# A change to a kernel

A Trainium2 kernel in Tile. Each change is traced through the code before it is run; then its result is given, and at the end why.

## The inputs

From the reference program:

~~~python
D_MODEL = 1024
BATCH = 1
SEQ = 128
DEPTH = 2
DEC_BATCH = 1
DEC_SEQ = 512
PAST_LEN = 128
GRID_W = 64
N_AH_LAYERS = (DEPTH + 1) // 2
N_ML_LAYERS = DEPTH // 2
A_HEADS = 4
A_KV_HEADS = 2
A_GROUP = A_HEADS // A_KV_HEADS
A_HEAD_DIM = 128
A_Q = A_HEADS * A_HEAD_DIM
A_KV = A_KV_HEADS * A_HEAD_DIM
Q_BLOCK = 128
ROPE_THETA = 10000.0
HY_CH = D_MODEL // 2
HY_BANDS = 8
HY_EMB = 1 + 2 * HY_BANDS
HY_W = 64
HY_TARGET = 1e-2
HY_FAST_PCT = 0.3
HY_SLOW_PCT = 1.5
HY_MAX_DECAY = math.log(HY_TARGET) / HY_FAST_PCT
HY_MIN_DECAY = math.log(HY_TARGET) / HY_SLOW_PCT
AH_IN = A_Q + 2 * A_KV + 3 * HY_CH
AH_OUT = A_Q + HY_CH
ML_HEADS = 8
ML_HEAD_DIM = D_MODEL // ML_HEADS
ML_W = ML_HEADS * ML_HEAD_DIM
ML_IN = 4 * ML_W + 4 * ML_HEADS
ML_CHUNK = 64
D_FF = 2816
NORM_EPS = 1e-6
NEG_BIG = -1e30
kernel_name = 'hybrid_diffusion_step'
~~~

The reference program's inputs, by name, type and shape:

~~~text
x_prompt: float32 [1, 128, 1024]
x_sample: float32 [1, 512, 1024]
cache_attn_k: float32 [1, 1, 128, 2, 128]
cache_attn_v: float32 [1, 1, 128, 2, 128]
state_mlstm_C: float32 [1, 1, 2, 8, 128, 128]
state_mlstm_n: float32 [1, 1, 2, 8, 128]
state_mlstm_m: float32 [1, 1, 2, 8]
c: float32 [1, 1024]
c_ctx: float32 [1024]
w_mod: float32 [2, 1024, 6144]
b_mod: float32 [2, 6144]
norm_mix_pre: float32 [2, 1024]
norm_mix_post: float32 [2, 1024]
norm_ffn_pre: float32 [2, 1024]
norm_ffn_post: float32 [2, 1024]
ffn_w_up: float32 [2, 1024, 5632]
ffn_conv_w: float32 [2, 3, 5632]
ffn_conv_b: float32 [2, 5632]
ffn_w_down: float32 [2, 2816, 1024]
ah_w_in: float32 [1, 1024, 2560]
ah_w_out: float32 [1, 1024, 1024]
attn_q_norm: float32 [1, 128]
attn_k_norm: float32 [1, 128]
hy_conv_w: float32 [1, 3, 1536]
hy_conv_b: float32 [1, 1536]
hy_w1: float32 [1, 17, 64]
hy_b1: float32 [1, 64]
hy_w2: float32 [1, 64, 64]
hy_b2: float32 [1, 64]
hy_w3: float32 [1, 64, 1024]
hy_b3: float32 [1, 1024]
hy_sin_freq: float32 [1, 2, 64]
hy_skip: float32 [1, 512]
ml_w_in: float32 [1, 1024, 4128]
ml_b_gates: float32 [1, 32]
ml_conv_w: float32 [1, 3, 2048]
ml_conv_b: float32 [1, 2048]
ml_head_norm: float32 [1, 1024]
ml_w_out: float32 [1, 1024, 1024]
~~~

## The kernel

This version passes the check below. Parts that the changes do not touch are left out, as marked.

~~~python
import math
from contextlib import ExitStack
import numpy as np
import concourse.bass as bass
import concourse.tile as tile
from concourse import mybir
from concourse._compat import with_exitstack
F32 = mybir.dt.float32
FR = mybir.dt.float32r
I32 = mybir.dt.int32
AF = mybir.ActivationFunctionType
ALU = mybir.AluOpType
AX = mybir.AxisListType
P = 128
D = 1024
KT = D // P
LS, LP = 512, 128
T = LS + LP
NTT = T // P
# ... lines 20 to 22 left out
HALVES = ((0, 1, 2), (3, 4))
# ... lines 24 to 27 left out
HC = 512
HE = 17
HW = 64
# ... lines 31 to 35 left out
for _name, _w in (
    ("g_mix0", 8), ("g_ffn0", 8), ("g_mix1", 8), ("g_ffn1", 8),
    ("fw0", 132), ("fb0", 44), ("fw1", 132), ("fb1", 44),
    ("hw", 36), ("hb", 12), ("hskip", 4),
    ("mw", 48), ("mb", 16), ("mnorm", 8), ("gb", 1), ("m0", 1),
    ("c", 16), ("hf0", 1), ("hb1", 1), ("hf1", 1), ("hb2", 1),
    ("idst", 40), ("comb", 2), ("bm0", 48), ("bm1", 48),
):
    VEC[_name] = (_n, _n + _w)
    _n += _w
NV = _n
def bc(ap, shape):
# ... lines 48 to 53 stand in the diff
        self.last = {}
        self.sides = []
        self.ready = set()
        self.cap = {"mm": 3, "aux": 2}
        self.slots = {k: [0.0] * n for k, n in self.cap.items()}
        self.fin = 0.0
        self.cold = 4500.0
        self.after = None
    @property
    def clock(self):
# ... lines 64 to 75 left out
    def avail(self, aps):
        t = 0.0
        for ap in aps:
            nm, bl = self.blocks(ap)
            w = self.wrote.get(nm)
            if w:
                t = max([t] + [w[q] for q in bl if q in w])
        return t
    def issue(self, eng, cost, outs, ins, lat=0.0):
        t = max(self.t[eng], self.avail(ins) + self.LAT)
        for o in outs + [i for i in ins if str(i.space) == bass.MemoryType.PSUM]:
            x = self.last.get(o.name)
            if x is not None and x[1] != eng:
# ... lines 89 to 101 left out
                w[q] = f
        for o in list(outs) + list(ins):
            x = self.last.get(o.name)
            if x is None or x[0] < f:
                self.last[o.name] = (f, eng)
# ... lines 107 to 116 stand in the diff
    def step(self, s):
        keep, self.fin = self.fin, 0.0
        s[2] = ()
        try:
            d = next(s[1])
        except StopIteration:
            self.sides = [x for x in self.sides if x is not s]
            self.fin = keep
            return
        s[0] = max(self.fin, s[0])
        if self.after is not None:
            s[0], self.after = max(self.clock, self.after), None
        if isinstance(d, (list, str)):
            s[2] = d
        elif d is not None:
            s[0] = self.clock + d
        self.fin = keep
    def pump(self):
        while True:
# ... lines 136 to 146 left out
        assert w is not None, [(x[1].__name__, x[2]) for x in self.sides]
        self.step(self.sides[n])
    def until(self, t):
        self.pump()
        while True:
            w, n = self.first()
            if w is None or w >= max(t, self.clock):
                return
            self.step(self.sides[n])
    def need(self, keys):
        for k in keys:
            while k not in self.ready:
                self.advance()
# ... lines 160 to 171 left out
    def gave(self, kind, ap):
        self.slots[kind].append(self.last[ap.name][0])
class Lane:
    def __init__(self, od, engine, key):
        self.od, self.engine, self.key = od, engine, key
# ... lines 177 to 190 left out
    def __getattr__(self, op):
        f = getattr(self.engine, op)
        def call(*args, **kw):
# ... lines 194 to 211 left out
            self.od.issue(self.key, self.cost(op, outs, ins), outs, ins)
            LOG.append((r.ins.name, self.key, self.od.t[self.key]))
# ... lines 214 to 217 left out
class Task:
    def __init__(self, run, src=None, prep=None, hold=False, keys=()):
        self.run, self.src, self.prep, self.hold, self.keys = run, src, prep, hold, keys
        self.w = None
class Bunch:
    def __init__(self, nc, od):
        self.tensor = nc.tensor
        self.vector, self.scalar = Lane(od, nc.vector, "DVE"), Lane(od, nc.scalar, "ACT")
        self.gpsimd, self.sync = Lane(od, nc.gpsimd, "POOL"), Lane(od, nc.sync, "SP")
@with_exitstack
def hybrid_step(ctx: ExitStack, tc: tile.TileContext, A: dict, O: dict):
    od = Order()
    nc = Bunch(tc.nc, od)
# ... lines 231 to 239 stand in the diff
    def const(shape, name, src=None, dt=F32):
        t = cst.tile(shape, dt, tag=name, name=name)
        if src is not None:
            nc.sync.dma_start(t, src)
        return t
    def page(name, dt=F32):
        return pp.tile([P, 648], dt, tag="pg", name=name)
    def row(name, dt=F32):
        return rp.tile([P, D], dt, tag="row", name=name)
    def small(name, n, dt=F32):
        return sp.tile([P, 8], dt, tag="sm", name=name)[:, :n]
    def mm(name):
        t = mmp.tile([P, 1024], F32, tag="mm", name=name)
        od.got("mm", t)
        return t
    def aux(name):
        t = auxp.tile([P, 512], F32, tag="aux", name=name)
        od.got("aux", t)
        return t
    def MM(out, lhsT, rhs, start=True, stop=True):
        r = nc.tensor.matmul(out, lhsT, rhs, start=start, stop=stop)
        n = 1
        for d in rhs.shape[1:]:
            n *= d
        t = max(107.0, n / 2.4 + 2.5)
        t = t if rhs.dtype == FR else max(214.0, 4 * n / 2.4 + 5.0)
        od.issue("PE", t, [out], [lhsT, rhs], 100.0)
        LOG.append((r.ins.name, "PE", od.t["PE"]))
    def TR(out, in_, idn=None):
        r = nc.tensor.transpose(out, in_, ident if idn is None else idn)
        od.issue("PE", 107.0, [out], [in_], 100.0)
        LOG.append((r.ins.name, "PE", od.t["PE"]))
# ... lines 272 to 275 left out
    def V(name, i=0, n=1, p0=0, p1=P):
        o = VEC[name][0]
        return vec[p0:p1, o + i : o + i + n]
    def split(h, l, src):
        nc.scalar.copy(h, src)
        nc.vector.tensor_tensor(l, src, h.bitcast(F32), op=ALU.subtract)
    def rsqrt(ss, n, scale, name, eps=EPS):
        v, y, a = small(name + "v", n), small(name + "y", n), small(name + "a", n)
        nc.vector.tensor_scalar(v, ss, scale, eps, op0=ALU.mult, op1=ALU.add)
        nc.vector.tensor_scalar(a.bitcast(I32), v.bitcast(I32), 1, None, op0=ALU.logical_shift_right)
        nc.vector.tensor_scalar(y.bitcast(I32), a.bitcast(I32), -1, RSQ, op0=ALU.mult, op1=ALU.add)
        for _ in range(3):
# ... lines 288 to 291 left out
    SPLIT3 = ((0, 0), (1, 0), (0, 1))
    def mm3(out, lhs, rhs, first=True, last=True):
# ... lines 294 to 305 left out
    def fm_task(src, act, name, evac, needs=()):
        def run(w):
            od.need(needs)
            od.take("mm")
            ps = mm(name)
            yield from fm_part(ps, w, act, 0)
            yield from fm_part(ps, w, act, 1)
            evac(ps[:, P : P + T])
            od.gave("mm", ps)
        return Task(run, src)
    def fm_head(specs, act, needs_a, needs_b):
        st = [None] * len(specs)
        def early(n):
            def run(w):
                od.need(needs_a)
                od.take("mm")
                st[n] = (mm(specs[n][1]), w)
                yield from fm_part(st[n][0], w, act, 0)
            return Task(run, specs[n][0], hold=True)
        def late(n):
            def run(_):
                od.need(needs_b)
                ps, w = st[n]
                yield from fm_part(ps, w, act, 1)
                specs[n][2](ps[:, P : P + T])
                od.gave("mm", ps)
                release()
            return Task(run)
# ... lines 334 to 358 stand in the diff
        w = lambda t: V(wname, t * nm + m)
        nc.scalar.activation(z[:, 0:T], ps, AF.Identity, bias=V(bname, m), scale=w(1))
        for a, b in ((0, LS), (LS, T)):
            nc.vector.scalar_tensor_tensor(
# ... lines 363 to 366 left out
    cs = const([P, KT, 4], "cs", dt=FR)
    sc = const([P, 16], "sc")
    nc.scalar.activation(sc, V("c", 0, 16), AF.Tanh, scale=0.5)
    nc.vector.scalar_tensor_tensor(sc, sc, 1.0, V("c", 0, 16), op0=ALU.add, op1=ALU.mult)
    nc.vector.tensor_scalar(sc, sc, 0.5, None, op0=ALU.mult)
    split(cs[:, :, 0:4:2], cs[:, :, 1:4:2], sc.rearrange("p (k s) -> p k s", s=2))
    mods = {}
    def mod_shift(l, s, pt, bias):
        m = const([P, KT, 2], f"mod_{l}{s}")
# ... lines 376 to 378 left out
        src = m if bias else pt3
# ... lines 380 to 385 left out
        mods[l, s] = m
        od.ready.add(("mod", l, s))
    def mod_early(l, s):
        st = {}
        def finish():
            r = st["r"]
            yield
            yield "aux"
            pt = aux(f"modt{l}{s}")
            for k in range(KT):
                MM(pt[:, 2 * k : 2 * k + 2], r[0:5, k * P : (k + 1) * P], V("comb", 0, 2, 0, 5))
            mod_shift(l, s, pt, False)
        def make(n, k):
            def run(w):
                if k == 0:
                    od.take("aux")
                    st["acc"] = aux(f"mod{l}{s}{n}")
                acc = st["acc"]
                od.until(od.avail(w))
                for j in range(2):
                    for q in range(2):
                        MM(acc[0:4, :], cs[:, 2 * k + j, :], w[q][:, j * 512 : j * 512 + 512],
                           k == 0 and j == 0 and q == 0, k == 3 and j == 1 and q == 1)
                if k == 3:
                    if n == 0:
                        st["r"] = row(f"modr{l}{s}")
                        nc.sync.dma_start(st["r"][4:5, :], A["b_mod"][l : l + 1, s * D : (s + 1) * D])
                    nc.scalar.copy(st["r"][0:4, n * 512 : n * 512 + 512], acc[0:4, :])
                    od.gave("aux", acc)
                    if n == 1:
                        od.spawn(finish())
                yield
# ... lines 418 to 425 stand in the diff
                yield "aux"
                pt = aux(f"modt{l}{s}")
                for k in range(KT):
                    for g in range(2):
                        MM(pt[:, 2 * k + g : 2 * k + g + 1], acc[g][:, k * P : (k + 1) * P], ones[:, 0:1])
                mod_shift(l, s, pt, True)
                return
            gain = row(f"modn{l}{s}")
            src = A["post_mix" if s == 2 else "post_ffn"][l : l + 1, :]
            nc.sync.dma_start(gain, src.broadcast_to([P, D]))
            for g in range(2):
                t = row(f"gate{l}{s}{g}")
                nc.sync.dma_start(t[0:1, :], A["b_mod"][l : l + 1, s * D : (s + 1) * D])
                for n in range(2):
                    c = slice(n * 512, n * 512 + 512)
                    yield "aux"
                    pb = aux(f"modb{l}{s}{g}{n}")
                    MM(pb, ones, acc[g][:, c], True, False)
                    MM(pb, ones[0:1, :], t[0:1, c], False, True)
                    nc.vector.tensor_tensor(t[:, c], pb, gain[:, c], op=ALU.mult)
# ... lines 446 to 480 stand in the diff
            else:
                nc.scalar.mul(xn[i], xs[i], r[:, j : j + 1])
        yield [("mod", l, s), ("mod", l, s + 1)]
        sh, gs = mods[l, s], mods[l, s + 1]
        for i in tiles:
            g = 0 if i < 4 else 1
            tk = slice(i * P, (i + 1) * P)
            od.side_after(xn[i])
            for b in range(2):
                yield "aux"
                ps = aux(f"{name}t{i}{b}")
                for q in range(4):
                    k = 4 * b + q
                    TR(ps[:, q * P : (q + 1) * P], xn[i][:, k * P : (k + 1) * P])
                y = page(f"{name}y{i}{b}")
                for q in range(4):
                    k = 4 * b + q
                    t = slice(q * P, (q + 1) * P)
                    nc.vector.tensor_scalar(y[:, t], ps[:, t], gs[:, k, g : g + 1], sh[:, k, g : g + 1],
                                            op0=ALU.mult, op1=ALU.add)
                od.gave("aux", ps)
                for q in range(4):
                    k = 4 * b + q
                    split(act[k][0][:, tk], act[k][1][:, tk], y[:, q * P : (q + 1) * P])
                yield 0
            od.ready.add((key, l, i))
    def boundary(pss, tiles, l, s, xs, nxt, name, key):
# ... lines 508 to 516 stand in the diff
        yield
# ... lines 518 to 534 stand in the diff
    C3 = pi2 - C1 - C2
    PIB = float(np.nextafter(np.float32(np.pi), np.float32(0)))
    def sin_arg(ps, fname, bname, name):
        x = page(name + "x")[:HW, :T]
        k = page(name + "k")[:HW, :T]
        nc.vector.tensor_scalar(x, ps, V(bname, 0, 1, 0, HW), V(fname, 0, 1, 0, HW), op0=ALU.add, op1=ALU.mult)
# ... lines 541 to 546 left out
    def block(b):
        if b == 4:
            return slice(LS, T)
        t0 = (b // 2) + 2 * P * (b % 2)
        return slice(t0, t0 + 2 * P - 1, 2)
    hy = {}
# ... lines 553 to 573 stand in the diff
        src, wt = z[:HE], w[:HE, 0:HW]
        for n, (fn, bn) in enumerate((("hf0", "hb1"), ("hf1", "hb2"))):
            yield "mm"
            ps = mm(f"hyp{n}")
            MM(ps[:HW, 0:512], wt, src[:, 0:512])
            MM(ps[:HW, 512:T], wt, src[:, 512:T])
            x = sin_arg(ps[:HW, 0:T], fn, bn, f"hys{n}")
            od.gave("mm", ps)
            h = page(f"hyh{n}")
            nc.scalar.activation(h[:HW, :T], x, AF.Sin)
            src, wt = h[:HW], w[:HW, HW : 2 * HW]
# ... lines 585 to 587 left out
        c = slice(0, HC)
# ... lines 589 to 609 left out
        for ft in range(2):
            gc, gs = row(f"gc{ft}"), row(f"gs{ft}")
            yield from forward(ft, hs, hd, c, gc, gs, f"g{ft}")
            G.append((gc, gs))
        gp = row("gp")
        yield "mm"
        ps = mm("gpp")
        for q, s_ in enumerate((hs[4], hd[4])):
            MM(ps[:, q * 512 : q * 512 + 512], hy["dfp"][:, q * P : (q + 1) * P], s_[:, c])
        nc.scalar.copy(gp, ps)
        od.gave("mm", ps)
        hy["G"], hy["gp"] = G, gp
        od.ready.add("G")
    vx, vt, yv, mix = {}, {}, {}, {}
    def gated_value(i, z1, zv):
        vx[i] = page(f"vx{i}")
        nc.vector.tensor_tensor(vx[i][:, 0:T], z1[:, 0:T], zv[:, 0:T], op=ALU.mult)
        if not vt:
# ... lines 628 to 640 stand in the diff
        for q in range(2):
            nc.sync.dma_start(hy["dfi"][q], A["idft_s"][q])
        hy["dip"] = page("dip")
        nc.sync.dma_start(hy["dip"][:, 0:256], A["idft_p"])
# ... lines 645 to 677 stand in the diff
            nc.gpsimd.tensor_tensor(tq, vp[:, 512:1024], gp[:, v : v + 512], op=ALU.mult)
            nc.vector.tensor_tensor(yp[n], yp[n], tq, op=op)
        yield
        pend = None
        for hf in range(2):
            cols = slice(hf * 256, hf * 256 + 256)
            ab = [page(f"ab{hf}{q}")[:, 0:512] for q in range(4)]
            for ft in range(2):
                C, S = page(f"vc{ft}{hf}")[:, 0:512], page(f"vs{ft}{hf}")[:, 0:512]
                yield from forward(ft, vt, vt, cols, C, S, f"v{ft}{hf}")
# ... lines 688 to 696 left out
                a, b = slice(0, 256), slice(256, 512)
                o = slice(ft * 256, ft * 256 + 256)
                nc.vector.tensor_tensor(ab[0][:, o], m1[:, a], m1[:, b], op=ALU.add)
                nc.vector.tensor_tensor(ab[2][:, o], m1[:, a], m1[:, b], op=ALU.subtract)
                nc.vector.tensor_tensor(ab[1][:, o], C[:, a], C[:, b], op=ALU.subtract)
                nc.vector.tensor_tensor(ab[3][:, o], C[:, a], C[:, b], op=ALU.add)
                yield
            if hf == 0:
# ... lines 705 to 712 stand in the diff
        nc.gpsimd.tensor_tensor(vx[i][:, 0:T], z[:, 0:T], vx[i][:, 0:T], op=ALU.mult)
        mix[4 + i] = vx[i]
        od.ready.add(("mix", 4 + i))
    at = {}
    def attn_setup():
        at["rope"] = page("rope")[:, 0:512].rearrange("p (i a b) -> p i a b", i=4, a=2)
        nc.sync.dma_start(at["rope"], A["rope"])
        at["qkg"] = row("qkg")[:, 0:768].rearrange("p (a b) -> p a b", a=6)
        nc.sync.dma_start(at["qkg"], A["qk_gain"])
        at["T"] = [page(f"qkT{h}") for h in range(NH + 2)]
        at["kc"] = const([P, 2 * P], "kc", A["cache_kT"])
        at["vv"] = [page(f"vv{i}") for i in range(3)]
        at["v"] = [at["vv"][i // 2][:, (i % 2) * 256 : (i % 2) * 256 + 256] for i in range(6)]
        nc.sync.dma_start(at["v"][5], A["cache_v"])
# ... lines 727 to 732 stand in the diff
        ss = small(f"qss{i}", 6)
        nc.vector.tensor_reduce(ss, n3, axis=AX.X, op=ALU.add)
        r = rsqrt(ss, 6, 1.0 / DH, f"qn{i}")
        nc.vector.tensor_tensor(n3, six(ps[:, 0:768]), bc(r.unsqueeze(2), [P, 6, P]), op=ALU.mult)
        if i == 4:
            nc.sync.dma_start(O["new_v"], at["v"][i])
        od.gave("mm", ps)
        yield
        nc.vector.tensor_tensor(n3, n3, at["qkg"], op=ALU.mult)
        if i == 4:
            nc.sync.dma_start(O["new_k"], sq[:, 512:768])
        else:
            t = six(page(f"qrt{i}")[:, 0:384])
            u = six(page(f"qru{i}")[:, 0:384])
            c = bc(at["rope"][:, i, 0, :].unsqueeze(1), [P, 6, 64])
            s = bc(at["rope"][:, i, 1, :].unsqueeze(1), [P, 6, 64])
# ... lines 749 to 769 left out
    def scores(kv, i, a):
        h, nm = 2 * kv + a, f"{2 * kv + a}{i}"
        tk = slice(i * P, (i + 1) * P)
        nk = 5 if i < 4 else 1
        ps = mm(f"s{nm}")
# ... lines 775 to 788 left out
    def attend():
        units = [(kv, i, a) for kv in range(2) for i in range(NTT) for a in range(2)]
        pth, seen = {}, {}
        def transposed(u, p):
            kv, i, a = u
            nk = 5 if i < 4 else 1
            pt = mm(f"pt{kv}{i}{a}")
            for b in range(nk):
                TR(pt[:, b * P : (b + 1) * P], p[:, b * P : (b + 1) * P])
            pth[u] = page(f"pt{kv}{i}{a}")
            nc.scalar.copy(pth[u][:, 0 : nk * P], pt[:, 0 : nk * P])
            od.gave("mm", pt)
        def values(u):
            kv, i, a = u
            nk = 5 if i < 4 else 1
            h, tk = 2 * kv + a, slice(i * P, (i + 1) * P)
            po = aux(f"po{kv}{i}{a}")
            for b in range(nk):
                v = at["v"][(b if b < 4 else 5) if i < 4 else 4]
                MM(po[:, 0:P], v[:, kv * P : (kv + 1) * P], pth[u][:, b * P : (b + 1) * P], b == 0, b == nk - 1)
            del pth[u]
            if h not in mix:
                mix[h] = page(f"mx{h}")
            nc.scalar.copy(mix[h][:, tk], po[:, 0:P])
            od.gave("aux", po)
# ... lines 814 to 823 stand in the diff
            nc.vector.reciprocal(rr, su)
            nc.vector.tensor_scalar(p, p, rr, None, op0=ALU.mult)
            yield
            yield "mm"
            transposed(u, p)
# ... lines 829 to 836 stand in the diff
        cur = {}
        for half in halves:
            c0, c1 = half[0] * P, half[-1] * P + P
            def prep(k, c0=c0, c1=c1, name=name):
                hh, hl = page(f"{name}h{k}{c0}", FR), page(f"{name}l{k}{c0}", FR)
                split(hh[:, 0 : c1 - c0], hl[:, 0 : c1 - c0], mix[order[k]][:, c0:c1])
                cur[c0, k] = hh, hl
            r += tm_tasks(
                lambda k, i, c0=c0: [x[:, i * P - c0 : i * P - c0 + P] for x in cur[c0, k]],
                lambda k: A[wname][order[k] * P : (order[k] + 1) * P, :], KT, half, f"{name}{half[0]}",
                lambda ps, t: od.spawn(boundary(ps, t, l, 2, xs, nxt(), f"{name}p{t[0]}", "af")),
                prep=prep, needs=lambda k, n=len(half): [key(q) for q in range(KT)] if n == 3 else [key(k)])
        return r
    def act_keys(tag, l, tiles):
        return [(tag, l, i) for i in tiles]
    def up_specs(l, act, hid):
# ... lines 853 to 863 left out
                hid[j] = page(f"hid{l}{j}")
                nc.gpsimd.tensor_tensor(hid[j][:, 0:T], st.pop(j)[:, 0:T], v[:, 0:T], op=ALU.mult)
            return f
        for j in range(NJ):
# ... lines 868 to 891 stand in the diff
                hh, hl = page(f"hh{l}{k}{c0}", FR), page(f"hl{l}{k}{c0}", FR)
                split(hh[:, 0 : c1 - c0], hl[:, 0 : c1 - c0], hid[k][:, c0:c1])
                cur[c0, k] = hh, hl
            ts += tm_tasks(
                lambda k, i, c0=c0: [x[:, i * P - c0 : i * P - c0 + P] for x in cur[c0, k]],
                lambda k: A["w_down"][l, k * P : (k + 1) * P, :], NJ, half, f"dn{l}{half[0]}",
                lambda ps, t: od.spawn(boundary(ps, t, l, 5, xs, nxt and nxt(), f"f{l}p{t[0]}", "am")),
                prep=prep)
        return ts
    class Lazy:
        def __init__(self, name):
            self.name, self.t = name, None
        def __call__(self):
            if self.t is None:
# ... lines 906 to 988 left out
        ps = aux("wsp")
# ... lines 990 to 1019 left out
    def head_mix(h):
# ... lines 1021 to 1024 left out
        ps = mm(f"vT{h}")
# ... lines 1026 to 1033 left out
        ps = mm(f"kT{h}")
# ... lines 1035 to 1045 left out
        ps = mm(f"ST{h}")
# ... lines 1047 to 1054 left out
        for d in range(2):
# ... lines 1056 to 1058 left out
            lhs = bc(sel[:, g : g + 1], [104, P])
# ... lines 1060 to 1131 left out
        ss = small(f"hss{h}", 5)
# ... lines 1133 to 1142 left out
        ps = mm(f"hT{h}")
# ... lines 1144 to 1149 left out
    tasks = []
    act0 = Lazy("a0")
    tasks += mod_early(0, 0) + mod_early(0, 1)
    zz = {}
    def u_spec(m):
        def f(ps):
            z = conv(ps, "hw", "hb", m, 12, f"zh{m}")
            zz[m] = z
            if m >= 8:
                od.spawn(gated_value(m - 8, zz.pop(m - 4), zz.pop(m)))
                if m == 11:
                    od.spawn(hyena_rest())
            elif m < 4:
                od.spawn(hy_out(m, zz.pop(m)))
        return (A["w_u"][m], f"u{m}", f)
    def hyena_rest():
        yield [("vt", i) for i in range(4)]
        yield from long_conv()
    ms = [x for i in range(4) for x in (4 + i, 8 + i)]
    k0, k1 = act_keys("am", 0, HALVES[0]), act_keys("am", 0, HALVES[1])
# ... lines 1170 to 1176 stand in the diff
    def begin_attn(_):
        attn_setup()
        yield
# ... lines 1180 to 1194 stand in the diff
        yield
    tasks.append(Task(consts1))
    hsp = [x for h in range(NMH) for x in head_specs(h)]
    hsp = [(A["w_gate"], "gates", gates)] + hsp
# ... lines 1199 to 1206 stand in the diff
    def fin_n(_):
# ... lines 1208 to 1214 stand in the diff
    def issue(n):
        while state["dma"] < min(n, len(wt_tasks)):
            t = wt_tasks[state["dma"]]
            t.raw = rw.tile([P, 1024], F32, tag="raw", name=f"wr{state['dma']}")
            three = len(t.src.shape) == 3
            nc.sync.dma_start(t.raw.rearrange("p (j c) -> p j c", j=2) if three else t.raw, t.src)
            state["dma"] += 1
    def prefetch():
        n = state["cur"]
        while state["split"] < len(wt_tasks) and state["live"] < BUFS:
            q = state["split"]
            t = wt_tasks[q]
            if q <= n:
                od.need(t.keys)
# ... lines 1229 to 1244 stand in the diff
        state["live"] -= 1
        prefetch()
    state["cur"] = 0
    hy["z"], hy["w"], hy["w3"] = page("hyz"), page("hyw"), row("hyw3")
    nc.sync.dma_start(hy["z"][:HE, :T], A["hy_z"])
    nc.sync.dma_start(hy["w"][:HE, 0:HW], A["hy_w1"])
    nc.sync.dma_start(hy["w"][:HW, HW : 2 * HW], A["hy_w2"])
    nc.sync.dma_start(hy["w3"][: HW + 1, :], A["hy_w3"])
    issue(3)
    hy["dft"] = [row(f"dft{q}") for q in range(2)]
    hy["dfp"] = page("dftp")
    od.spawn(filters())
    def load_filters():
        for q in range(2):
            nc.sync.dma_start(hy["dft"][q], A["dft_s"][q])
        nc.sync.dma_start(hy["dfp"][:, 0:256], A["dft_p"])
        yield
    def prologue_x():
        junk = row("junk")
# ... lines 1264 to 1278 stand in the diff
            release()
    od.drain()
def _consts():
    f64 = np.float64
    out = {"ident": np.eye(P, dtype=np.float32)}
    def parts(n, t, f, sc=1.0):
        a = 2.0 * np.pi * (f[:, None] + 0.5) * t[None, :] / n
        return np.cos(a) * sc, np.sin(a) * sc
# ... lines 1287 to 1290 left out
    for par in range(2):
        c_, s_ = parts(1024, 2 * p + par, f)
        for comp, m in enumerate((c_, s_)):
            for q in range(2):
                s[q, :, par * 2 + comp, :] = m[:, q * P : (q + 1) * P].T
                iv[q, :, par * 2 + comp, :] = m[q * P : (q + 1) * P, :] / 512.0
# ... lines 1297 to 1319 left out
    row = np.repeat(np.arange(LS // 64), 64).astype(np.float32)
# ... lines 1321 to 1335 left out
def _layout(i):
    f = np.float32
    A = _consts()
    A["x"] = np.concatenate([i["x_sample"][0], i["x_prompt"][0]], 0)
    def tiles(w):
# ... lines 1341 to 1409 left out
def kernel(**inputs):
# ... lines 1411 to 1414 left out
    A = {k: nc.dram_tensor(f"in_{k}", a.shape, mybir.dt.from_np(a.dtype), kind="ExternalInput").ap()
# ... lines 1416 to 1430 left out
~~~

## The check

Each version is built for the chip and then run in the instruction-level simulator with its race detector on. The run must end, and the outputs must be finite and agree with the reference within bounds. A version can fail by a data race, a semaphore race, a deadlock, NaN or inf, wrong values, a read of memory that it has not written, or a refusal by the build. The simulator fills memory that was never written with NaN and refuses most reads of bytes that still belong to an earlier tile. Tile gives a tile its slot at its first write; tiles of one tag take their slots in the order in which the code first writes them, while other ready work may be reordered; a deadlock over slots is found when the kernel is built.

## Change 1, to the kernel above

~~~diff
--- before.py
+++ after.py
@@ -48,6 +48,7 @@
     return ap.broadcast_to(list(shape))
 class Order:
     LAT = 125.0
+    SLACK = 1000.0
     def __init__(self):
         self.t = dict.fromkeys(("PE", "DVE", "ACT", "POOL", "SP"), 0.0)
         self.wrote = {}
@@ -107,10 +108,12 @@
         self.fin = max(self.fin, f)
     def side_after(self, *aps):
         self.after = self.avail(aps)
-    def spawn(self, gen, after=()):
-        self.sides.append([max(self.clock, self.avail(after)), gen, ()])
+    def spawn(self, gen, after=(), low=False):
+        self.sides.append([max(self.clock, self.avail(after)), gen, (), low])
     def when(self, s):
         r = s[2]
+        if s[3] and not r:
+            return max(s[0], self.t["DVE"] - self.SLACK, self.t["ACT"] - self.SLACK)
         if isinstance(r, str):
             return max(s[0], min(self.slots[r])) if self.slots[r] else None
         return s[0] if all(k in self.ready for k in r) else None
@@ -231,9 +234,10 @@
     ctx.enter_context(tc.manual_schedule())
     cst = ctx.enter_context(tc.tile_pool(name="cst", bufs=1))
     wp = ctx.enter_context(tc.tile_pool(name="wp", bufs=3))
-    rw = ctx.enter_context(tc.tile_pool(name="rw", bufs=4))
+    rw = ctx.enter_context(tc.tile_pool(name="rw", bufs=3))
+    mw = ctx.enter_context(tc.tile_pool(name="mw", bufs=3))
     rp = ctx.enter_context(tc.tile_pool(name="rp", bufs=11))
-    pp = ctx.enter_context(tc.tile_pool(name="pp", bufs=45))
+    pp = ctx.enter_context(tc.tile_pool(name="pp", bufs=42))
     sp = ctx.enter_context(tc.tile_pool(name="sp", bufs=24))
     mmp = ctx.enter_context(tc.tile_pool(name="mmp", bufs=3, space=bass.MemoryType.PSUM))
     auxp = ctx.enter_context(tc.tile_pool(name="auxp", bufs=2, space=bass.MemoryType.PSUM))
@@ -334,25 +338,37 @@
         return [early(n) for n in range(len(specs))] + [late(n) for n in range(len(specs))]
     def tm_tasks(lhs, src, nk, tiles, name, finish, prep=None, needs=lambda k: (), single=False):
         pss = {}
+        held = {}
+        def step(k, i, w):
+            a = lhs(k, i)
+            od.until(od.avail(list(w) + list(a)))
+            for q, (x, y) in enumerate(SPLIT3):
+                for n in range(2):
+                    s = slice(n * 512, n * 512 + 512)
+                    MM(pss[i][:, s], a[x], w[y][:, s], k == 0 and q == 0, k == nk - 1 and q == 2)
         def make(k):
             def run(w):
                 od.need(needs(k))
+                held[k] = w
+                if k == nk - 2:
+                    yield
+                    return
                 for i in tiles:
                     if k == 0:
                         od.take("mm")
                         pss[i] = mm(f"{name}_{i}")
-                    a = lhs(k, i)
-                    od.until(od.avail(list(w) + list(a)))
-                    for q, (x, y) in enumerate(SPLIT3):
-                        for n in range(2):
-                            s = slice(n * 512, n * 512 + 512)
-                            MM(pss[i][:, s], a[x], w[y][:, s], k == 0 and q == 0, k == nk - 1 and q == 2)
+                    if k == nk - 1:
+                        step(k - 1, i, held[k - 1])
+                        yield
+                    step(k, i, w)
                     if k == nk - 1 and single:
                         finish(pss[i], i)
                     yield
-                if k == nk - 1 and not single:
-                    finish(dict(pss), tiles)
-            return Task(run, src(k), prep=None if prep is None else (lambda: prep(k)), keys=needs(k))
+                if k == nk - 1:
+                    release()
+                    if not single:
+                        finish(dict(pss), tiles)
+            return Task(run, src(k), prep=None if prep is None else (lambda: prep(k)), keys=needs(k), hold=k == nk - 2)
         return [make(k) for k in range(nk)]
     def conv(ps, wname, bname, m, nm, name):
         z = page(name)
@@ -418,8 +434,7 @@
             src = A["w_mod"][l, k * 256 : (k + 1) * 256, s * D + n * 512 : s * D + n * 512 + 512]
             return Task(run, src.rearrange("(j p) c -> p j c", p=P))
         return [make(n, k) for n in range(2) for k in range(4)]
-    def mod_tasks(l, s, keys=()):
-        acc = []
+    def mod_section(l, s):
         def finish():
             yield
             if s not in (2, 5):
@@ -446,35 +461,46 @@
                     od.gave("aux", pb)
                 mods[l, s, g] = t
             od.ready.add(("mod", l, s))
-        def make(k):
-            def go(w):
-                if k == 0:
-                    od.need(keys)
-                    acc.extend(row(f"acc{l}{s}{g}") for g in range(2))
-                    nc.vector.tensor_scalar(acc[0], w, sc[:, 0:1], None, op0=ALU.mult)
-                    nc.scalar.mul(acc[1], w, sc[:, 1:2])
-                else:
-                    c = sc[:, 2 * k : 2 * k + 2]
-                    nc.vector.scalar_tensor_tensor(acc[0], w, c[:, 0:1], acc[0], op0=ALU.mult, op1=ALU.add)
-                    nc.scalar.mul(w, w, c[:, 1:2])
-                    nc.gpsimd.tensor_tensor(acc[1], acc[1], w, op=ALU.add)
-                if k == KT - 1:
-                    od.spawn(finish(), acc)
-            return Task(None, A["w_mod"][l, k * P : (k + 1) * P, s * D : (s + 1) * D], prep=go, keys=keys)
-        return [make(k) for k in range(KT)]
+        def load(k):
+            w = mw.tile([P, D], F32, tag="mw", name=f"mw{l}{s}{k}")
+            nc.sync.dma_start(w, A["w_mod"][l, k * P : (k + 1) * P, s * D : (s + 1) * D])
+            return w
+        w = [load(0), load(1)]
+        acc = [row(f"acc{l}{s}{g}") for g in range(2)]
+        for k in range(KT):
+            if k + 2 < KT:
+                w.append(load(k + 2))
+            od.side_after(w[k])
+            yield
+            c = sc[:, 2 * k : 2 * k + 2]
+            if k == 0:
+                nc.vector.tensor_scalar(acc[0], w[k], c[:, 0:1], None, op0=ALU.mult)
+                nc.scalar.mul(acc[1], w[k], c[:, 1:2])
+            else:
+                nc.vector.scalar_tensor_tensor(acc[0], w[k], c[:, 0:1], acc[0], op0=ALU.mult, op1=ALU.add)
+                nc.scalar.mul(w[k], w[k], c[:, 1:2])
+                nc.gpsimd.tensor_tensor(acc[1], acc[1], w[k], op=ALU.add)
+        od.spawn(finish(), acc)
+    def mod_chain(sections, keys):
+        yield list(keys)
+        for l, s in sections:
+            yield from mod_section(l, s)
+    def spawn_mods(*sections, keys=()):
+        def run(_):
+            od.spawn(mod_chain(sections, keys), low=True)
+            yield
+        return Task(run)
     def new_act(name):
         return [(page(f"{name}h{k}", FR), page(f"{name}l{k}", FR)) for k in range(KT)]
-    def pre_norm(xs, tiles, l, s, act, name, key, junk=None):
+    def pre_norm(xs, tiles, l, s, act, name, key, xn):
         n = len(tiles)
         ss = small(name + "ss", n)
-        xn = {}
         for j, i in enumerate(tiles):
-            xn[i] = row(f"{name}n{i}") if junk is None else junk
             nc.scalar.activation(xn[i], xs[i], AF.Square, accum_out=ss[:, j : j + 1])
-            if junk is not None:
-                xn[i] = xs[i]
         yield
         r = rsqrt(ss, n, 1.0 / D, name)
+        if l == 0 and s == 0:
+            xn = xs
         for j, i in enumerate(tiles):
             if j % 2:
                 nc.vector.tensor_scalar(xn[i], xs[i], r[:, j : j + 1], None, op0=ALU.mult)
@@ -508,9 +534,13 @@
         n = len(tiles)
         ss = small(name + "ss", n)
         t = {}
+        BF = mybir.dt.bfloat16
+        junk = page(name + "j").bitcast(BF)[:, 0:D]
         for j, i in enumerate(tiles):
             t[i] = row(f"{name}t{i}")
-            nc.scalar.activation(t[i], pss[i], AF.Square, accum_out=ss[:, j : j + 1])
+            nc.scalar.copy(t[i], pss[i])
+            od.gave("mm", pss[i])
+            nc.scalar.activation(junk, t[i], AF.Square, accum_out=ss[:, j : j + 1])
             if xs[i] is None:
                 xs[i] = row(f"x{i}")
                 nc.sync.dma_start(xs[i], A["x"][i * P : (i + 1) * P, :])
@@ -518,17 +548,14 @@
         r = rsqrt(ss, n, 1.0 / D, name)
         yield [("mod", l, s)]
         for j, i in enumerate(tiles):
-            nc.vector.scalar_tensor_tensor(t[i], pss[i], r[:, j : j + 1], mods[l, s, 0 if i < 4 else 1],
+            nc.vector.scalar_tensor_tensor(t[i], t[i], r[:, j : j + 1], mods[l, s, 0 if i < 4 else 1],
                                            op0=ALU.mult, op1=ALU.mult)
-            od.gave("mm", pss[i])
-        for i in tiles:
             nc.vector.tensor_tensor(xs[i], xs[i], t[i], op=ALU.add)
             if nxt is None:
                 nc.sync.dma_start(O["y"][i * P : (i + 1) * P, :], xs[i])
         if nxt is None:
             return
-        yield
-        yield from pre_norm(xs, tiles, l + (s == 5), 3 if s == 2 else 0, nxt, name + "n", key)
+        yield from pre_norm(xs, tiles, l + (s == 5), 3 if s == 2 else 0, nxt, name + "n", key, t)
     pi2 = 2.0 * math.pi
     C1 = 6.28125
     C2 = float(np.float32(np.float32(pi2 - C1) // 2.0**-22 * 2.0**-22))
@@ -553,21 +580,23 @@
     def forward(ft, src_c, src_s, cols, C, S, name):
         n = cols.stop - cols.start
         for comp, src, dst in ((0, src_c, C), (1, src_s, S)):
-            yield "mm"
-            ps = mm(f"{name}f{comp}")
+            one = n <= 256
+            yield "aux" if one else "mm"
+            ps = (aux if one else mm)(f"{name}f{comp}")
+            w = 256 if one else 512
             for par in range(2):
                 for q in range(2):
                     o = (par * 2 + comp) * 256 + ft * P
-                    MM(ps[:, par * 512 : par * 512 + n], hy["dft"][q][:, o : o + P],
+                    MM(ps[:, par * w : par * w + n], hy["dft"][q][:, o : o + P],
                        src[par * 2 + q][:, cols], q == 0, q == 1)
             t = page(f"{name}o{comp}")[:, 0:n]
-            nc.scalar.copy(t, ps[:, 512 : 512 + n])
+            nc.scalar.copy(t, ps[:, w : w + n])
             nc.vector.tensor_tensor(dst[:, 0:n], ps[:, 0:n], t, op=ALU.add)
             if comp == 0:
                 nc.vector.tensor_tensor(dst[:, n : 2 * n], ps[:, 0:n], t, op=ALU.subtract)
             else:
                 nc.vector.scalar_tensor_tensor(dst[:, n : 2 * n], ps[:, 0:n], -1.0, t, op0=ALU.mult, op1=ALU.add)
-            od.gave("mm", ps)
+            od.gave("aux" if one else "mm", ps)
             yield
     def filters():
         z, w, w3 = hy["z"], hy["w"], hy["w3"]
@@ -628,13 +657,14 @@
             for b in range(5):
                 vt[b] = page(f"vt{b}")
         yield
-        yield "mm"
-        ps = mm(f"vxt{i}")
-        for b in range(5):
-            TR(ps[:, b * P : (b + 1) * P], vx[i][:, block(b)])
-        for b in range(5):
-            nc.scalar.copy(vt[b][:, i * P : (i + 1) * P], ps[:, b * P : (b + 1) * P])
-        od.gave("mm", ps)
+        for bs in ((0, 1, 2, 3), (4,)):
+            yield "aux"
+            ps = aux(f"vxt{i}")
+            for b in bs:
+                TR(ps[:, b % 4 * P : b % 4 * P + P], vx[i][:, block(b)])
+            for b in bs:
+                nc.scalar.copy(vt[b][:, i * P : (i + 1) * P], ps[:, b % 4 * P : b % 4 * P + P])
+            od.gave("aux", ps)
         od.ready.add(("vt", i))
     def load_idft():
         hy["dfi"] = [row(f"dfi{q}") for q in range(2)]
@@ -645,33 +675,37 @@
     def inverse(i, ab, yp):
         ch = slice(i * P, (i + 1) * P)
         cl = (i % 2) * P
-        ps = mm(f"iy{i}")
+        ps = aux(f"iy{i}")
         for par in range(2):
             for n, (ft, comp) in enumerate(((0, 0), (0, 1), (1, 0), (1, 1))):
                 o = (par * 2 + comp) * 256
                 MM(ps[:, par * 256 : par * 256 + 256],
                    ab[par * 2 + comp][:, ft * 256 + cl : ft * 256 + cl + P],
                    hy["dfi"][ft][:, o : o + 256], n == 0, n == 3)
+        ys = vx[i][:, 0:LS].rearrange("p (t a) -> p t a", a=2)
+        nc.vector.scalar_tensor_tensor(ys, ys, V("hskip", i), ps.rearrange("p (a t) -> p t a", a=2),
+                                       op0=ALU.mult, op1=ALU.add)
+        od.gave("aux", ps)
+        yield "aux"
+        ps = aux(f"iz{i}")
         for q in range(2):
-            MM(ps[:, 512:T], yp[q][:, ch], hy["dip"][:, q * P : (q + 1) * P], q == 0, q == 1)
-        ys = vx[i][:, 0:LS].rearrange("p (t a) -> p t a", a=2)
-        nc.vector.scalar_tensor_tensor(ys, ys, V("hskip", i), ps[:, 0:LS].rearrange("p (a t) -> p t a", a=2),
+            MM(ps[:, 0:P], yp[q][:, ch], hy["dip"][:, q * P : (q + 1) * P], q == 0, q == 1)
+        nc.vector.scalar_tensor_tensor(vx[i][:, LS:T], vx[i][:, LS:T], V("hskip", i), ps[:, 0:P],
                                        op0=ALU.mult, op1=ALU.add)
-        nc.vector.scalar_tensor_tensor(vx[i][:, LS:T], vx[i][:, LS:T], V("hskip", i), ps[:, LS:T],
-                                       op0=ALU.mult, op1=ALU.add)
-        od.gave("mm", ps)
+        od.gave("aux", ps)
         od.ready.add(("y", i))
     def long_conv():
         yield ["G"]
         G, gp = hy["G"], hy["gp"]
-        yield "mm"
-        ps = mm("vpp")
+        vp = row("vpc")
         for q in range(2):
-            MM(ps[:, q * 512 : q * 512 + 512], hy["dfp"][:, q * P : (q + 1) * P], vt[4][:, 0:HC])
-        vp = row("vpc")
-        nc.scalar.copy(vp, ps)
-        od.gave("mm", ps)
-        yp = (page("ypr")[:, 0:512], page("ypi")[:, 0:512])
+            yield "aux"
+            ps = aux("vpp")
+            MM(ps, hy["dfp"][:, q * P : (q + 1) * P], vt[4][:, 0:HC])
+            nc.scalar.copy(vp[:, q * 512 : q * 512 + 512], ps)
+            od.gave("aux", ps)
+        ypr = row("yp")
+        yp = (ypr[:, 0:512], ypr[:, 512:1024])
         for n, (u, v, op) in enumerate(((0, 512, ALU.subtract), (512, 0, ALU.add))):
             tq = page(f"vpt{n}")[:, 0:512]
             nc.vector.tensor_tensor(yp[n], vp[:, 0:512], gp[:, u : u + 512], op=ALU.mult)
@@ -705,8 +739,8 @@
                 load_idft()
             yield
             for i in (2 * hf, 2 * hf + 1):
-                yield "mm"
-                inverse(i, ab, yp)
+                yield "aux"
+                yield from inverse(i, ab, yp)
                 yield
     def hy_out(i, z):
         yield [("y", i)]
@@ -727,6 +761,8 @@
     def qkv_evac(ps, i):
         nc.scalar.copy(at["v"][i], ps[:, 768:1024])
         six = lambda x: x.rearrange("p (a b) -> p a b", a=6)
+        if i > 1:
+            yield [("qk", i - 2)]
         sq = row(f"qsq{i}")
         n3 = six(sq[:, 0:768])
         nc.scalar.activation(sq[:, 0:768], ps[:, 0:768], AF.Square)
@@ -814,10 +850,10 @@
             seen[h] = seen.get(h, 0) + 1
             if seen[h] == NTT:
                 od.ready.add(("mix", h))
-        def unit(u):
+        def unit(n, u):
             kv, i, a = u
             nk = 5 if i < 4 else 1
-            yield [("qk", j) for j in (range(NTT - 1) if i < 4 else (4,))]
+            yield [("qk", j) for j in range(NTT)] + [("at", j) for j in range(n - 3)]
             yield "mm"
             p, su, rr = scores(*u)
             yield
@@ -829,8 +865,9 @@
             yield
             yield "aux"
             values(u)
-        for u in units:
-            od.spawn(unit(u))
+            od.ready.add(("at", n))
+        for n, u in enumerate(units):
+            od.spawn(unit(n, u))
     def out_proj(mix, wname, order, l, nxt, xs, halves, name):
         r = []
         key = lambda k: ("mix", l, order[k]) if l else ("mix", order[k])
@@ -868,24 +905,13 @@
             specs.append((A["w_up"][l, j], f"g{l}{j}", gate(j)))
             specs.append((A["w_up"][l, NJ + j], f"u{l}{j}", value(j)))
         return specs
-    def weave(tasks, extra, start):
-        out = list(tasks[:start])
-        rest = tasks[start:]
-        n = 0
-        for q, t in enumerate(rest):
-            out.append(t)
-            while n < len(extra) and n * len(rest) < (q + 1) * len(extra):
-                out.append(extra[n])
-                n += 1
-        return out + extra[n:]
     NPRE = 3
-    def ffn(l, act, nxt, xs, extra):
+    def ffn(l, act, nxt, xs):
         hid, cur = {}, {}
         specs = up_specs(l, act, hid)
         ka, kb = act_keys("af", l, HALVES[0]), act_keys("af", l, HALVES[1])
         ts = fm_head(specs[:NPRE], act, ka, kb)
         ts += [fm_task(s, act, n, f) for s, n, f in specs[NPRE:]]
-        ts = weave(ts, extra, 2 * NPRE)
         for half in HALVES:
             c0, c1 = half[0] * P, half[-1] * P + P
             def prep(k, c0=c0, c1=c1):
@@ -1170,7 +1196,7 @@
     tasks += fm_head([u_spec(m) for m in ms[:NPRE]], act0, k0, k1)
     tasks += [fm_task(*u_spec(m)[:1], act0, *u_spec(m)[1:]) for m in ms[NPRE:]]
     qs = []
-    for half in ((0, 1), (2, 3), (4,)):
+    for half in HALVES:
         qs.append(tm_tasks(lambda k, i: [x[:, i * P : (i + 1) * P] for x in act0[k]],
                            lambda k: A["w_in0"][k * P : (k + 1) * P, 0:D], KT, half, f"qkv{half[0]}",
                            lambda ps, i: od.spawn(qkv_evac(ps, i)), single=True))
@@ -1180,15 +1206,15 @@
     def spawn_attn(_):
         attend()
         yield
-    md = mod_tasks(0, 3) + mod_tasks(0, 4) + mod_tasks(0, 2, [("y", i) for i in range(4)])
     x0 = [fm_task(*u_spec(m)[:1], act0, *u_spec(m)[1:]) for m in range(4)]
-    tasks += [Task(begin_attn)] + qs[0] + qs[1] + qs[2] + [Task(spawn_attn)] + weave(x0, md, 0)
+    tasks += x0 + [Task(begin_attn), spawn_mods((0, 3), (0, 4), (0, 2), keys=[("y", i) for i in range(4)])]
+    tasks += qs[0] + qs[1] + [Task(spawn_attn)]
     xs = [None] * NTT
     act1 = Lazy("a1")
     tasks += out_proj(mix, "w_out0", [4, 5, 6, 7, 0, 1, 2, 3], 0, act1, xs, HALVES, "o0")
     act2 = Lazy("a2")
-    md = [t for l, s in ((0, 5), (1, 0), (1, 1)) for t in mod_tasks(l, s)]
-    tasks += ffn(0, act1, act2, xs, md)
+    tasks.append(spawn_mods((0, 5), (1, 0), (1, 1)))
+    tasks += ffn(0, act1, act2, xs)
     def consts1(_):
         ml["msk"] = const([P, 2, P], "msk", A["tmask"])
         ml["n"] = const([P, 16], "ntile")
@@ -1199,8 +1225,7 @@
     ka, kb = act_keys("am", 1, HALVES[0]), act_keys("am", 1, HALVES[1])
     ts = fm_head(hsp[:NPRE], act2, ka, kb)
     ts += [fm_task(s, act2, n, f) for s, n, f in hsp[NPRE:]]
-    md = [t for s in (3, 4, 2) for t in mod_tasks(1, s)]
-    ts = weave(ts, md, 8)
+    ts.insert(8, spawn_mods((1, 3), (1, 4), (1, 2)))
     tasks += ts
     act3 = Lazy("a3")
     tasks += out_proj(mix1, "w_out1", list(range(8)), 1, act3, xs, ((0, 1), (2,), (3, 4)), "o1")
@@ -1208,7 +1233,8 @@
         nc.sync.dma_start(O["new_n"], ml["n"])
         yield
     tasks.append(Task(fin_n))
-    tasks += ffn(1, act3, None, xs, mod_tasks(1, 5))
+    tasks.append(spawn_mods((1, 5)))
+    tasks += ffn(1, act3, None, xs)
     wt_tasks = [t for t in tasks if t.src is not None]
     state = {"dma": 0, "split": 0, "live": 0}
     AHEAD, BUFS = 2, 3
@@ -1229,16 +1255,13 @@
             elif not all(k in od.ready for k in t.keys):
                 return
             issue(q + 1)
-            if t.run is None:
-                t.prep(t.raw)
-            else:
-                h = wp.tile([P, 1024], FR, tag="wh", name=f"wh{q}")
-                l = wp.tile([P, 1024], FR, tag="wl", name=f"wl{q}")
-                split(h, l, t.raw)
-                t.w = (h, l)
-                if t.prep is not None:
-                    t.prep()
-                state["live"] += 1
+            h = wp.tile([P, 1024], FR, tag="wh", name=f"wh{q}")
+            l = wp.tile([P, 1024], FR, tag="wl", name=f"wl{q}")
+            split(h, l, t.raw)
+            t.w = (h, l)
+            if t.prep is not None:
+                t.prep()
+            state["live"] += 1
             state["split"] += 1
             issue(state["split"] + 3)
     def release():
@@ -1264,15 +1287,13 @@
         x = [row(f"xa{i}") for i in range(NTT)]
         for i in range(NTT):
             nc.sync.dma_start(x[i], A["x"][i * P : (i + 1) * P, :])
-        od.spawn(pre_norm(x, list(range(NTT)), 0, 0, act0(), "pn0", "am", junk), x)
+        od.spawn(pre_norm(x, list(range(NTT)), 0, 0, act0(), "pn0", "am", [junk] * NTT), x)
     od.spawn(load_filters())
     prologue_x()
     for t in tasks:
         if t.src is not None:
             state["cur"] = wt_tasks.index(t)
         prefetch()
-        if t.run is None:
-            continue
         for _ in t.run(t.w):
             od.pump()
         if t.src is not None and not t.hold:
~~~

### Trace

**Step 1. Inventory.**
- `Order`: adds `SLACK`; side entries become 4-lists with `low`; `when` delays low sides.
- Pools: `rw` 4→3 slots, new `mw` 3 slots, `pp` 45→42.
- `tm_tasks`: task nk-2 is held, and nk-1 issues both k steps per tile.
- `mod_tasks` becomes `mod_section`, `mod_chain`, `spawn_mods`, with tag `mw`.
- `pre_norm`/`boundary`: PSUM is copied to row `t`; bf16 `junk` lies on a page; `t` doubles as `xn`.
- `forward`, `gated_value`, `inverse`, `long_conv`: narrow work moves from `mm` to `aux`; `yp` becomes one row.
- `qkv_evac` waits on `("qk", i-2)`; attention gets a window of four units; qkv uses HALVES; `x0` precedes qkv; the weaves go.
- `prefetch` and the main loop lose the `run is None` path.

**Step 2. Space.** `rw` loses 4096 B, `mw` adds 3·4096 = 12288 B, and pages lose 3·2592 = 7776 B: a net +416 B. The new pools other than `cst` add to 24576 + 12288 + 12288 + 45056 + 108864 + 768 = 203840 B. The Trainium skill's SBUF page gives about 208 KiB usable, leaving about 9,000 B for `cst`. The visible constants (`vec` of 668 words, 2672 B; `kc` 1024; `msk` 1024; and smaller ones) are near 7 KiB, but several are left out, so the total cannot be formed. No overflow is shown.

**Step 3. Does `rw` with three slots suffice?** `issue(3)` loads raws 0, 1, 2. Splitting raw 0 makes `split` 1, and `issue(state["split"] + 3)` loads raw 3, whose slot is raw 0's, already read by `split(h, l, t.raw)`. At split s the unsplit raws are s, s+1, s+2: three. The last trips are bounded by `min(n, len(wt_tasks))`. Sufficient.

**Step 4. `mw` by hand.** Before the loop: w0, w1. Trip 0 loads w2 (three live) and uses w0. Trip 1 loads w3 into w0's slot, after w0's DVE and ACT accesses were emitted. Trip 5 loads w7; trips 6 and 7 load nothing. The next section's two loads find w5 and w6 spent. `acc` is written at k == 0 before any read, and `nc.scalar.mul(w[k], ...)` after the DVE read is a WAR that Tile tracks.

**Step 5. Held weights.** For nk = 8, task 6 stores `held[6] = w`, yields and returns; `hold` skips its release. Task 7 issues step 6 then step 7 for each tile, so the stop flag is on the last matmul and the start flag was at k = 0. Only then does `release()` let a new `wh`/`wl` pair take slot 6. Live pairs are at most three: 6, 7 and 8, equal to `wp` and `BUFS`. The main loop releases 7. For nk = 22 the same holds at 20 and 21. The prep pages `cur[c0, 6]` are read before that release too.

**Step 6. Aux banks.** Narrow `forward` writes columns 0:256 and 256:512 of one bank. Group par 0 ends (q = 1) before par 1 starts. On the PSUM page, `first_mm` clears bits and not data, so the finished first group survives. The ACT copy feeds `t`, which the DVE instruction reads, so ACT and DVE are ordered in the bank. `n` is 256 for values and 512 for filters, which keep `mm`. In `gated_value`, block 4 uses offset 4 % 4 = 0 in its own aux tile. `inverse` splits 512 and 128 columns into two tiles, each given back. DVE operations keep one PSUM input.

Two `aux("vpp")` tiles share a `name=` string; each is given back before the next is written.

**Step 7. Boundary.** `nc.scalar.copy(t[i], pss[i])` writes the row before the Square and before the in-place multiply. `pss` is never read after `od.gave`. `junk` is 648 fp32 = 1296 bf16, and 1024 fit; nothing reads it, and the sums go to fp32 `ss`. In `pre_norm`, `t[i]` is overwritten only after its addition into `xs[i]`. The prologue passes `junk` and rebinds `xn = xs` only at l == 0 and s == 0; layer 1 arrives with l = 1. Values are preserved.

**Step 8. Do the new waits form a cycle?** Evac 0 and 1 wait on nothing new; evac 2 waits on qk 0, 3 on qk 1, 4 on qk 2. Unit n waits on units 0 to n-4, all emitted without needing n. The mod chain waits on y, which comes from `long_conv` and not from the chain. `boundary` waits on mods made by that chain. All these point backwards. One question stays: evac 2 holds an `mm` slot while waiting, and if evac 0's transposes ask for `mm`, tiles 3 and 4 could hold the other two. Evac 0 returns its own slot with `od.gave("mm", ps)` before rope, but which bank kind the transposes use is left out, so no cycle is demonstrated.

**Step 9. Row slots, 11.** In `long_conv`, while `dfi` is loaded for hf 0 and `dft` is still needed for hf 1: G 4, `dft` 2, `dfi` 2, `yp` 1 = 9. `qkg` makes 10, `qsq0` 11, `qsq1` would make 12. Is that met? `x0` now runs first: four tasks of about 24·640/2.4 ns = 6.4 µs, then three qkv tiles near 10 µs each, about 56 µs after `hyena_rest` is spawned. The convolution's visible work is of similar size, and G rows fall dead during hf 1. So the overlap is possible but not shown.

Later, `xs` 5 + `acc` 2 + `modn` 1 + gate 1 + next `acc` 2 = 11; the second gate row comes after `acc[0]`'s last read, so it stays 11. At boundary 0: `t` 3 + `xs` 3 + gates 2 + `modn` 1 + old `acc` 2 = 11 at most.

**Step 10. Pages, 42.** During `x0`: act0 16, vx 4, vt 5, z 4, dft/dip pages 2, `ab` 4, C/S 2, with temporaries: about 40. The ten attention pages are mostly first written at evac time, again after the convolution if the timing above holds. `yp` moving to a row removes two. Tight, without a visible overflow.

**Step 11. Weighing.** Data flow, bank reuse and the weight, raw and `mw` slots close on printed lines. The riskiest new access is the reuse of a held weight's slot, closed by `release()` standing after the loop over tiles. The remaining exposure is a slot deadlock over rows or pages, or over `mm` slots in the qkv evacuation, depending on modelled times and omitted lines. Over rows, the `("qk", i - 2)` wait and the earlier `x0` both lower it. The forecast is that the version passes, with deadlock as the main alternative.

Verdict before the run: it passes the check (chance of passing: 60 in 100).

### Result

The version deadlocked.

~~~text
DeadlockException: Deadlock detected!
Tile x4_3406 (needed by I-3407, InstDMACopy from kernel.py::197) is waiting for a slot of tag 'row' of pool 'rp' (bufs=11); all of that tag's slots are held by acc020_3102, acc021_3103, o0p0t0_3165, o0p0t1_3170, o0p0t2_3175, o0p3t3_3398, o0p3t4_3403, x0_3168, x1_3173, x2_3178, x3_3401.
If the tiles on a line above must be live at the same time, raise bufs= for their tag or give some of them another tag.
  line 1439, in kernel: with tile.TileContext(nc) as tc:
~~~

## Trying a fix

All 11 slots of `row` are held: `acc020`, `acc021`, five `o0p..t` rows and `x0` to `x3`; `x4` would be the twelfth. `acc020` and `acc021` still wait for `finish`, and no gate row exists, so mod (0,2) was unfinished. `boundary` writes its `t` and `x` rows before `yield [("mod", l, s)]`. Formerly the `pss` stayed held until that wait was over. The added `od.gave("mm", pss[i])` frees them early, so tiles 3 and 4 add theirs: 3+3+2+2+2 = 12. Step 9 counted one boundary only. A repair can keep rows untaken until gates and next mods are ready and the earlier half's `t` rows are spent. Even then two overlapping halves need 2+5+5 = 12. The same slip sits in the two chains spawned before `ffn`, whose `acc` rows could meet a pending boundary.

~~~diff
--- before.py
+++ after.py
@@ -535,4 +535,10 @@
         ss = small(name + "ss", n)
         t = {}
+        waits = [("mod", l, s)]
+        if nxt is not None:
+            ln, sn = l + (s == 5), 3 if s == 2 else 0
+            waits += [("mod", ln, sn), ("mod", ln, sn + 1)]
+            waits += act_keys(key, ln, range(tiles[0]))
+        yield waits
         BF = mybir.dt.bfloat16
         junk = page(name + "j").bitcast(BF)[:, 0:D]
@@ -1214,5 +1220,5 @@
     tasks += out_proj(mix, "w_out0", [4, 5, 6, 7, 0, 1, 2, 3], 0, act1, xs, HALVES, "o0")
     act2 = Lazy("a2")
-    tasks.append(spawn_mods((0, 5), (1, 0), (1, 1)))
+    tasks.append(spawn_mods((0, 5), (1, 0), (1, 1), keys=act_keys("af", 0, range(NTT))))
     tasks += ffn(0, act1, act2, xs)
     def consts1(_):
@@ -1234,5 +1240,5 @@
         yield
     tasks.append(Task(fin_n))
-    tasks.append(spawn_mods((1, 5)))
+    tasks.append(spawn_mods((1, 5), keys=act_keys("af", 1, range(NTT))))
     tasks += ffn(1, act3, None, xs)
     wt_tasks = [t for t in tasks if t.src is not None]
~~~

At layer 0 the first boundary needs 2 gates + 3 `t` + 3 `x` = 8 rows, and the second 2+5+2 = 9. The later chain peaks at 11 with `xs`. The `mm` tiles are held longer, but the mod chain and `pre_norm` take only `aux`, so the waits point backwards. No space is added. A second slot deadlock over pages, or over rows in left-out layer 1 code, may have been hidden; that is the main risk. Chance of passing: 66 in 100.

The patched version passed the check.

The run confirms that the row deadlock is gone; the patched version was not run on a chip. It cures the fault, but holds `mm` tiles until the waits end, so early release is lost where gates are late. The waits for the next mods and the `keys=` hunks were not tested alone. With `nxt` None no half waits for the earlier one; there 5 + 2 + 5 = 12 rows is still avoided only by order of issue. The words "Even then" before the patch were wrong: once the earlier half's `t` rows are spent, the second boundary needs 2+5+2 = 9 rows, and 12 is the count when those rows are still live. The peak of 11 for the later chain also rests on timing, because no key makes the `acc` rows of (1, 1) wait for `finish` of (0, 5).

## Why change 1 failed

The deciding rule, a tile waiting for a slot of its tag, comes from the message. The gates need rows that the `t` tiles hold, and the `t` tiles wait for the gates.

Before the change two things protected these lines: the first half held all three `mm` slots until its multiply, so the second half could not begin its accumulators, and the (0, 2) modulation ran in tasks placed before `out_proj`.

On a chip. The build stops while the instructions are being ordered, so no program exists and nothing reaches a chip.

The trace in hindsight. Step 9 went wrong. Its sum "`t` 3 + `xs` 3 + gates 2 + `modn` 1 + old `acc` 2 = 11 at most" covers one boundary and assumes that the second starts only after the first has finished.

Step 7 quoted the early `od.gave` and checked only that `pss` is not read afterwards. It did not list the ordering lost with the old position, which kept the second half out of PSUM.

Step 8's "All these point backwards" followed keys only. A boundary holding rows while it waits for a chain that needs rows becomes a cycle through slots once too few slots are left for the chain. Step 9's later sum with "`xs` 5" likewise leaves out `t` rows beside the ungated sections; the patched version adds `keys=` to the two chains spawned before `ffn`. The possible `qsq1` row overlap and the `mm` question in the qkv evacuation stand in lines that the patch leaves unchanged, and the patched version passed.

To carry over. When a change releases a PSUM slot earlier or moves producers into a side chain, recount each tag's live tiles with every newly concurrent consumer included. Where a consumer takes slots before waiting for a producer that needs slots of the same tag, check that the pool has enough slots for both, and for every other live tile of that tag, at once; otherwise make the consumer wait first.
